# A change to a kernel

A Trainium2 kernel in Tile. Each change is traced through the code before it is run; then its result is given, and at the end why.

## The inputs

From the reference program:

~~~python
D_MODEL = 2048
BATCH = 1
SEQ = 256
DEPTH = 2
DEC_BATCH = 8
DEC_SEQ = 8
PAST_LEN = 2048
PAGE_SIZE = 128
N_MEM = 256
MEM_HEADS = 4
MEM_WIDTH = D_MODEL // 4
MEM_HEAD_DIM = MEM_WIDTH // MEM_HEADS
TOKEN_WIDTH = D_MODEL - MEM_WIDTH
CONV_WIDTH = 3
WINDOW = 128
HEAD_DIM = 64
N_HEADS = TOKEN_WIDTH // HEAD_DIM
N_KV_HEADS = 4
GROUP = N_HEADS // N_KV_HEADS
KV_WIDTH = N_KV_HEADS * HEAD_DIM
D_FF = ((8 * D_MODEL + 3 * 256 - 1) // (3 * 256)) * 256
N_CONV_LAYERS = (DEPTH + 1) // 2
N_ATTN_LAYERS = DEPTH // 2
EPS = 1e-6
kernel_name = "hybrid_conv_swa_sink_memxattn_decoder_step"
_drawn_inputs = setup_inputs
def setup_inputs(seed: int = 0) -> dict:
    key = jax.random.key(seed)
    ks = jax.random.split(key, 24)
    f32 = jnp.float32
    nrm = lambda k, shape, scale: jax.random.normal(k, shape, f32) * scale
    gain = lambda k, shape: 1.0 + 0.01 * jax.random.normal(k, shape, f32)
    d = D_MODEL
    return {
        "x_prompt": nrm(ks[0], (BATCH, SEQ, d), 1.0),
        "x_sample": nrm(ks[1], (DEC_BATCH, DEC_SEQ, d), 1.0),
        "mem_prompt": nrm(ks[2], (BATCH, N_MEM, d), 1.0),
        "state_conv": nrm(ks[3], (N_CONV_LAYERS, DEC_BATCH, CONV_WIDTH - 1, TOKEN_WIDTH), 1.0),
        "cache_win_k": nrm(ks[4], (N_ATTN_LAYERS, DEC_BATCH, WINDOW, N_KV_HEADS, HEAD_DIM), 1.0),
        "cache_win_v": nrm(ks[5], (N_ATTN_LAYERS, DEC_BATCH, WINDOW, N_KV_HEADS, HEAD_DIM), 1.0),
        "cache_mem_k": nrm(ks[6], (DEPTH, DEC_BATCH, N_MEM, MEM_HEADS, MEM_HEAD_DIM), 1.0),
        "cache_mem_v": nrm(ks[7], (DEPTH, DEC_BATCH, N_MEM, MEM_HEADS, MEM_HEAD_DIM), 1.0),
        "norm_mix": gain(ks[8], (DEPTH, d)),
        "norm_mem": gain(ks[9], (DEPTH, d)),
        "w_mem_kv": nrm(ks[10], (DEPTH, d, 2 * MEM_WIDTH), d ** -0.5),
        "norm_ffn": gain(ks[11], (DEPTH, d)),
        "w_gate": nrm(ks[12], (DEPTH, d, D_FF), d ** -0.5),
        "w_up": nrm(ks[13], (DEPTH, d, D_FF), d ** -0.5),
        "w_down": nrm(ks[14], (DEPTH, D_FF, d), D_FF ** -0.5),
        "conv_w_in": nrm(ks[15], (N_CONV_LAYERS, d, 3 * TOKEN_WIDTH + MEM_WIDTH), d ** -0.5),
        "conv_w": nrm(ks[16], (N_CONV_LAYERS, CONV_WIDTH, TOKEN_WIDTH), CONV_WIDTH ** -0.5),
        "conv_w_out": nrm(ks[17], (N_CONV_LAYERS, TOKEN_WIDTH + MEM_WIDTH, d), (TOKEN_WIDTH + MEM_WIDTH) ** -0.5),
        "attn_w_in": nrm(ks[18], (N_ATTN_LAYERS, d, TOKEN_WIDTH + 2 * KV_WIDTH + MEM_WIDTH), d ** -0.5),
        "attn_sinks": nrm(ks[19], (N_ATTN_LAYERS, N_HEADS), 0.5),
        "attn_w_out": nrm(ks[20], (N_ATTN_LAYERS, TOKEN_WIDTH + MEM_WIDTH, d), (TOKEN_WIDTH + MEM_WIDTH) ** -0.5),
        "norm_final": gain(ks[21], (d,)),
    }
def setup_inputs(seed=0):
    import zlib
    import numpy as np
    out = dict(_drawn_inputs(seed))
    spreads = {}
    factors = {'norm_mix': 3.512,
     'norm_mem': 31.459,
     'norm_ffn': 27.669,
     'attn_sinks': 64.0,
     'norm_final': 30.404,
     'cache_mem_k': 4.026,
     'cache_mem_v': 3.916}
    for name, (base, spread) in spreads.items():
        noise = np.random.default_rng([zlib.crc32(name.encode()), seed]).standard_normal(out[name].shape)
        drawn = base * np.exp(spread * noise) if base else spread * noise
        out[name] = __import__('jax').numpy.asarray(drawn.astype(out[name].dtype))
    for name, factor in factors.items():
        out[name] = (out[name] * factor).astype(out[name].dtype)
    return out
~~~

## The kernel

This version passes the check below.

~~~python
from contextlib import ExitStack
import numpy as np
import concourse.bass as bass
import concourse.tile as tile
from concourse import mybir
from concourse._compat import with_exitstack
F32 = mybir.dt.float32
F32R = mybir.dt.float32r
AF = mybir.ActivationFunctionType
ALU = mybir.AluOpType
AX = mybir.AxisListType
PSUM = bass.MemoryType.PSUM
P = 128
D = 2048
KT = D // P
TP = 256
TS = 64
T = TP + TS
NB = 8
NM = 256
MH = 4
TW = 1536
NT = TW // P
DFF = 5632
FT = DFF // P
PARTS = (15, 15, 14)
CH = 8
SUB = 4
EPS = 1e-6
NEG = -3.0e38
MIXED = [NT + h for h in range(MH)] + list(range(NT))
OUT_K = ((MIXED,), (MIXED[:10], MIXED[10:]))
def _stream_order():
    order = []
    for i in (1, 0):
        order += [("w_mem_kv", i, k, n) for k in range(KT) for n in range(MH)]
        order += [("w_mem_kv", i, k, MH + n) for k in range(KT) for n in range(MH)]
    conv_n = [3 * NT + h for h in range(MH)]
    for j in range(NT):
        conv_n += [NT + j, 2 * NT + j, j]
    attn_n = list(range(NT, NT + 8)) + list(range(NT))
    for i in range(2):
        w_in, w_out, ns = (("conv_w_in", "conv_w_out", conv_n), ("attn_w_in", "attn_w_out", attn_n))[i]
        order += [(w_in, 0, k, n) for n in ns for k in range(KT)]
        for ks in OUT_K[i]:
            order += [(w_out, 0, k, n) for n in range(KT) for k in ks]
        f0 = 0
        for np_ in PARTS:
            for j in range(f0, f0 + np_):
                order += [("w_gate", i, k, j) for k in range(KT)]
                order += [("w_up", i, k, j) for k in range(KT)]
            order += [("w_down", i, k, n) for n in range(KT) for k in range(f0, f0 + np_)]
            f0 += np_
    return order
ORDER = _stream_order()
NCH = len(ORDER) // CH
assert NCH * CH == len(ORDER)
HEADS = [(12 * p + t, 12 * p + 6 + t) for p in range(2) for t in range(6)]
@with_exitstack
def decoder_kernel(ctx, tc, I, O):
    nc = tc.nc
    wraw = ctx.enter_context(tc.tile_pool(name="wraw", bufs=4))
    whl = ctx.enter_context(tc.tile_pool(name="whl", bufs=6))
    big = ctx.enter_context(tc.tile_pool(name="big", bufs=1))
    cst = ctx.enter_context(tc.tile_pool(name="cst", bufs=1))
    wk = ctx.enter_context(tc.tile_pool(name="wk", bufs=2))
    sm = ctx.enter_context(tc.tile_pool(name="sm", bufs=4))
    mm = ctx.enter_context(tc.tile_pool(name="mm", bufs=3, space=PSUM))
    at = ctx.enter_context(tc.tile_pool(name="at", bufs=5, space=PSUM))
    dram = ctx.enter_context(tc.tile_pool(name="dram", bufs=1, space=bass.MemoryType.DRAM))
    raws, ready = {}, {}
    state = {"raw": 0, "next": 0, "at": 0, "step": 0, "units": 2}
    behind, due = {}, {}
    def fetch(upto):
        while state["raw"] < min(upto, NCH):
            c = state["raw"]
            raws[c] = wraw.tile([P, CH * P], F32, tag="raw", name=f"raw{c}")
            if c:
                ins = nc.sync.dma_start(raws[c], I["w"][c])
            else:
                nc.sync.dma_start(raws[c][:, :SUB * P], I["w"][c][:, :SUB * P])
                load_memory(0, 1)
                ins = nc.sync.dma_start(raws[c][:, SUB * P:], I["w"][c][:, SUB * P:])
            state["raw"] += 1
            if c in behind:
                with tc.issue_after(ins.ins):
                    behind.pop(c)()
    def prepare(upto):
        while state["next"] < min(upto, NCH * CH // SUB):
            g = state["next"]
            c, o = g * SUB // CH, g * SUB % CH * P
            fetch(c + 1)
            part = raws[c][:, o:o + SUB * P]
            hi = whl.tile([P, SUB * P], F32R, tag="hi", name=f"hi{g}")
            lo = whl.tile([P, SUB * P], F32R, tag="lo", name=f"lo{g}")
            nc.scalar.activation(hi, part, AF.Copy)
            nc.vector.tensor_tensor(lo, part, hi.bitcast(F32), ALU.subtract)
            ready[g] = (hi, lo)
            state["next"] += 1
            if g * SUB % CH == 0 and c in due:
                due.pop(c)()
    AHEAD = 4
    def weights(what, n=1):
        i = state["at"]
        assert ORDER[i][0] == what
        state["at"] = i + n
        g = i // SUB
        prepare(g + AHEAD)
        for old in [k for k in ready if k < g]:
            del ready[old]
        hi, lo = ready[g]
        s = slice((i % SUB) * P, (i % SUB + n) * P)
        return hi[:, s], lo[:, s]
    def load(name, shape, eng=nc.gpsimd):
        t = cst.tile(shape, F32, tag=name, name=name)
        eng.dma_start(t, I[name])
        return t
    ones = cst.tile([P, P], F32, tag="ones", name="ones")
    nc.vector.memset(ones, 1.0)
    eps = cst.tile([P, 1], F32, tag="eps", name="eps")
    nc.vector.memset(eps, EPS)
    gains = load("gains", [P, 7 * KT], nc.scalar)
    mem = big.tile([P, KT, NM], F32, tag="xl", name="mem")
    x = big.tile([P, KT, T], F32, tag="x", name="x")
    cmask = cst.tile([P, 384 + 136 + P + 4], F32, tag="cmask", name="cmask")
    mask_p = cmask[:, 0:384]
    mask_s = cmask[:, 384:520]
    ident = cmask[:, 520:648]
    own4 = cmask[:, 648:652]
    convw = cst.tile([P, NT * 3], F32, tag="convw", name="convw")
    cstate = cst.tile([P, NT, NB, 2], F32, tag="cstate", name="cstate")
    sinkp = cst.tile([P, NT, 2], F32, tag="sinkp", name="sinkp")
    sinks = cst.tile([P, 2], F32, tag="sinks", name="sinks")
    def load_memory(k0, k1):
        nc.sync.dma_start(mem[:, k0:k1], I["memT"][:, k0:k1])
    def load_x(k):
        nc.sync.dma_start(x[:, k:k + 4], I["xT"][:, k:k + 4])
    def load_rest():
        for t, name in ((cmask, "cmask"), (convw, "convw"), (cstate, "cstate"), (sinkp, "sinkp"), (sinks, "sinks")):
            nc.sync.dma_start(t, I[name])
    cached = {}
    def load_cached(i, h, which):
        if h == MH:
            i, h = i + 1, 0
        if i < 2:
            cached[which, i, h] = []
            for g in range(2):
                t = wk.tile([P, 4, NM], F32, tag="ca", name=f"{which}{i}_{h}_{g}", bufs=4)
                nc.sync.dma_start(t, I[which][i, h, :, 4 * g:4 * g + 4])
                cached[which, i, h].append(t)
    behind[0] = lambda: (load_memory(1, 2), load_memory(2, 4))
    for c in range(1, 7):
        behind[c] = lambda c=c: load_memory(2 * c + 2, 2 * c + 4)
    rowsq = cst.tile([P, 5, 2], F32, tag="rowsq", name="rowsq")
    def load_rows(j):
        piece = wk.tile([P, 4, NM], F32, tag="ca", name=f"rows{j}", bufs=4)
        flat = piece.rearrange("p a b -> p (a b)")
        nc.sync.dma_start(flat, I["rows"][j // 2, :, j % 2 * (D // 2):(j % 2 + 1) * (D // 2)])
        def square():
            nc.scalar.activation(flat, flat, AF.Square, accum_out=rowsq[:, j // 2, j % 2:j % 2 + 1])
        return square
    def rows_behind(c, j):
        def issue():
            due[c + 1] = load_rows(j)
        behind[c] = issue
    for j in range(4):
        rows_behind(8 + j, j)
    behind[12] = load_rest
    for c in range(4):
        behind[13 + 2 * c] = lambda c=c: load_x(4 * c)
    for j in range(4, 10):
        rows_behind(18 + 2 * (j - 4) if j < 6 else 16 + j, j)
    behind[29] = lambda: load_cached(0, 0, "cmk")
    behind[31] = lambda: load_cached(0, 0, "cmv")
    behind[NCH // 2] = lambda: nc.sync.dma_start(O["wk_c"], I["cwk"][:, 8:])
    behind[NCH // 2 + 8] = lambda: nc.sync.dma_start(O["wv_c"], I["cwv"][:, 8:])
    def gain(row, k):
        return gains[:, row * KT + k:row * KT + k + 1]
    def split_scaled(hi, lo, src, g):
        nc.scalar.activation(hi, src, AF.Copy, scale=g)
        nc.vector.scalar_tensor_tensor(lo, src, g, hi.bitcast(F32), ALU.mult, ALU.subtract)
    def split(hi, lo, src):
        nc.scalar.activation(hi, src, AF.Copy)
        nc.vector.tensor_tensor(lo, src, hi.bitcast(F32), ALU.subtract)
    class SumSq:
        def __init__(self, n, name):
            self.acc, self.n, self.name = None, n, name
        def add(self, src):
            if self.acc is None:
                self.acc = wk.tile([P, T], F32, tag="acc", name=f"acc_{self.name}", bufs=1)
                nc.gpsimd.tensor_tensor(self.acc[:, :self.n], src, src, ALU.mult)
            else:
                sq = wk.tile([P, T], F32, tag="sq", name=f"sq_{self.name}", bufs=2)
                nc.gpsimd.tensor_tensor(sq[:, :self.n], src, src, ALU.mult)
                nc.gpsimd.tensor_tensor(self.acc[:, :self.n], self.acc[:, :self.n], sq[:, :self.n], ALU.add)
    def rsqrt(out, total, n):
        v = wk.tile([P, T], F32, tag="sq", name="rs_v", bufs=2)[:, :n]
        r = wk.tile([P, T], F32, tag="sq", name="rs_r", bufs=2)[:, :n]
        nc.vector.tensor_scalar(v, total, 1.0 / D, EPS, ALU.mult, ALU.add)
        nc.scalar.activation(r, v, AF.Sqrt)
        nc.vector.reciprocal(r, r)
        nc.vector.tensor_tensor(v, v, r, ALU.mult)
        nc.vector.tensor_tensor(v, v, r, ALU.mult)
        nc.vector.tensor_scalar(v, v, -0.5, 1.5, ALU.mult, ALU.add)
        nc.vector.tensor_tensor(out, r, v, ALU.mult)
    def spread(out, cols, n):
        m = cols.shape[1]
        dg = wk.tile([P, m, P], F32, tag="e", name="dgs", bufs=2)
        nc.vector.tensor_tensor(dg, ident.unsqueeze(1).broadcast_to([P, m, P]), cols.unsqueeze(2).broadcast_to([P, m, P]),
                                ALU.mult)
        ps = at.tile([P, 512], F32, tag="at", name="spread")
        nc.tensor.matmul(ps[:, :n], lhsT=ones, rhs=dg.rearrange("p m q -> p (m q)")[:, :n], start=True, stop=True)
        nc.scalar.activation(out, ps[:, :n], AF.Copy)
    def row_scale(ss):
        n = ss.n
        ps = mm.tile([P, 512], F32, tag="mm", name=f"ss_{ss.name}")
        nc.tensor.matmul(ps[:, :n], lhsT=ones, rhs=ss.acc[:, :n], start=True, stop=True)
        rb = wk.tile([P, T], F32, tag="rb", name=f"rb_{ss.name}", bufs=1)
        rsqrt(rb[:, :n], ps[:, :n], n)
        return rb
    queue, running = [], []
    ROUND = 16
    def step():
        state["step"] += 1
        while queue and len(running) < state["units"]:
            g = queue.pop(0)
            running.append([g, next(g), 0])
        for u in running:
            u[2] += 1
        for kind in range(3):
            for u in list(running):
                wait, at_step, of = u[1]
                if of == kind and u[2] > wait and at_step in (None, state["step"] % ROUND):
                    try:
                        u[1] = next(u[0])
                        u[2] = 0
                    except StopIteration:
                        running.remove(u)
    def finish():
        while queue or running:
            step()
    def product(what, xh, xl, nk, ps, n=T):
        for k in range(nk):
            step()
            hi, lo = weights(what)
            nc.tensor.matmul(ps[:, :n], lhsT=hi, rhs=xh[:, k], start=(k == 0), stop=False)
            nc.tensor.matmul(ps[:, :n], lhsT=hi, rhs=xl[:, k], start=False, stop=False)
            nc.tensor.matmul(ps[:, :n], lhsT=lo, rhs=xh[:, k], start=False, stop=(k == nk - 1))
    def mm_tile(name):
        return mm.tile([P, 512], F32, tag="mm", name=name)
    def at_tile(name):
        return at.tile([P, 512], F32, tag="at", name=name)
    def w320(name, bufs=2, tag=None):
        return wk.tile([P, T], F32, tag=tag or name, name=name, bufs=bufs)
    class Norm:
        def __init__(self, row, name, scale=None):
            self.row = row
            self.ss = None if scale else SumSq(T, name)
            self.scale = scale
            self.h = big.tile([P, KT, T], F32R, tag="xh", name=f"xh_{name}")
            self.l = big.tile([P, KT, T], F32R, tag="xl", name=f"xl_{name}")
            self._rb = None
        def add(self, k):
            split_scaled(self.h[:, k], self.l[:, k], x[:, k], gain(self.row, k))
            if self.ss:
                self.ss.add(x[:, k])
        @property
        def rb(self):
            if self._rb is None:
                self._rb = row_scale(self.ss) if self.ss else self.scale()
            return self._rb
    fetch(1)
    ps = mm_tile("warm")
    for _ in range(8):
        nc.tensor.matmul(ps[:, :P], lhsT=ones, rhs=ones, start=True, stop=True)
    mem_scale = wk.tile([P, T], F32, tag="rb", name="rb_mem", bufs=1)[:, :NM]
    row_col = cst.tile([P, 5], F32, tag="memc", name="row_col")
    mhl = big.tile([P, 2 * KT, NM], F32R, tag="H", name="memhl")
    mh, ml = mhl[:, :KT], mhl[:, KT:]
    kv, kept = {}, {}
    def columns(m0, m1):
        tot = sm.tile([P, 3], F32, tag="rtot", name="rtot", bufs=1)[:, :m1 - m0]
        nc.vector.tensor_tensor(tot, rowsq[:, m0:m1, 0], rowsq[:, m0:m1, 1], ALU.add)
        rsqrt(row_col[:, m0:m1], tot, m1 - m0)
    def first_scale():
        columns(2, 5)
        rb = wk.tile([P, T], F32, tag="rb", name="rb_first", bufs=1)
        spread(rb, row_col[:, 2:5], T)
        return rb
    def keep(i, mkT, mv):
        nc.vector.tensor_tensor(mkT, mkT, mem_scale.unsqueeze(1).broadcast_to([P, MH, NM]), ALU.mult)
        nc.gpsimd.dma_start(O["mk"][i], mkT)
        kept["k"] = dram.tile([P, MH, NM], F32, tag="mkT", name="mkT_kept")
        nc.gpsimd.dma_start(kept["k"], mkT)
        kept["v"] = dram.tile([P, 2, 512], F32, tag="mv", name="mv_kept")
        nc.gpsimd.dma_start(kept["v"], mv)
    for i in (1, 0):
        pk = [at_tile(f"pk{i}_{n}") for n in range(MH)]
        for k in range(KT):
            split_scaled(mh[:, k], ml[:, k], mem[:, k], gain(2 + i, k))
            if not i and k == 2:
                spread(mem_scale, row_col[:, :2], NM)
                keep(1, mkT, mv)
            for n in range(MH):
                hi, lo = weights("w_mem_kv")
                nc.tensor.matmul(pk[n][:, :NM], lhsT=hi, rhs=mh[:, k], start=(k == 0), stop=False)
                nc.tensor.matmul(pk[n][:, :NM], lhsT=hi, rhs=ml[:, k], start=False, stop=False)
                nc.tensor.matmul(pk[n][:, :NM], lhsT=lo, rhs=mh[:, k], start=False, stop=(k == KT - 1))
        mkT = cst.tile([P, MH, NM], F32, tag="mkT", name=f"mkT{i}")
        for n in range(MH):
            if i:
                nc.scalar.activation(mkT[:, n], pk[n][:, :NM], AF.Copy)
            else:
                nc.vector.tensor_tensor(mkT[:, n], pk[n][:, :NM], mem_scale, ALU.mult)
        if not i:
            nc.gpsimd.dma_start(O["mk"][i], mkT)
            norm0 = Norm(0, "mix0", first_scale)
        pv = [mm_tile(f"pv{i}_{m}") for m in range(2)]
        for k in range(KT):
            hi, lo = weights("w_mem_kv", MH)
            for m in range(2):
                s = slice(m * P, (m + 1) * P)
                nc.tensor.matmul(pv[m], lhsT=mh[:, k, s], rhs=hi, start=(k == 0), stop=False)
                nc.tensor.matmul(pv[m], lhsT=mh[:, k, s], rhs=lo, start=False, stop=False)
                nc.tensor.matmul(pv[m], lhsT=ml[:, k, s], rhs=hi, start=False, stop=(k == KT - 1))
            if i and k == 13:
                columns(0, 2)
            if not i:
                norm0.add(k)
        mv = cst.tile([P, 2, 512], F32, tag="mv", name=f"mv{i}")
        for m in range(2):
            nc.vector.tensor_scalar_mul(mv[:, m], pv[m], row_col[:, m:m + 1])
        nc.gpsimd.dma_start(O["mv"][i], mv)
        kv[i] = mkT, mv
    MSCALE = float(P) ** -0.5
    def softmax_rows(ps, name):
        mx = sm.tile([P, 2], F32, tag="c_mx", name=f"mx_{name}")
        nc.vector.tensor_reduce(mx, ps.rearrange("p (b m) -> p b m", b=2), AX.X, ALU.max)
        nm = sm.tile([P, 2], F32, tag="c_nm", name=f"nm_{name}")
        nc.vector.tensor_scalar_mul(nm, mx, -MSCALE)
        e = wk.tile([P, 2, NM], F32, tag="e", name=f"e_{name}", bufs=2)
        tot = sm.tile([P, 2], F32, tag="c_tot", name=f"tot_{name}")
        for b in range(2):
            nc.scalar.activation(e[:, b], ps[:, b * NM:(b + 1) * NM], AF.Exp, bias=nm[:, b:b + 1], scale=MSCALE,
                                 accum_out=tot[:, b:b + 1])
        nc.vector.reciprocal(tot, tot)
        for b in range(2):
            nc.vector.tensor_scalar_mul(e[:, b], e[:, b], tot[:, b:b + 1])
        return e
    def transposed(e, name):
        ps = at_tile(f"pT_{name}")
        for m in range(2):
            for b in range(2):
                nc.tensor.transpose(ps[:, m * NM + b * P:m * NM + (b + 1) * P], e[:, b, m * P:(m + 1) * P], ident)
        pT = wk.tile([P, 2, NM], F32, tag="pT", name=f"pTs_{name}", bufs=2)
        nc.scalar.activation(pT, ps.rearrange("p (m q) -> p m q", m=2), AF.Copy)
        return pT
    def cross_attention(i, h, q, mxh, mxl):
        mkT, mv = kv[i]
        yield 2, 4, 1
        ck = cached.pop(("cmk", i, h))
        sp = at_tile(f"s_{i}_{h}")
        for b in range(2):
            nc.tensor.matmul(sp[:, b * NM:(b + 1) * NM], lhsT=q[:, b * P:(b + 1) * P], rhs=mkT[:, h], start=True, stop=True)
        ep = softmax_rows(sp, f"p{i}_{h}")
        yield -1, None, 2
        ss = at_tile(f"ss_{i}_{h}")
        for b in range(NB):
            c, g = b % 4, b // 4
            nc.tensor.matmul(ss[32 * c:32 * c + 32, g * NM:(g + 1) * NM], lhsT=q[:, TP + 32 * g:TP + 32 * g + 32],
                             rhs=ck[g][:, c], start=True, stop=True)
        load_cached(i, h + 1, "cmk")
        es = softmax_rows(ss, f"s{i}_{h}")
        yield 8, 13, 0
        pT = transposed(ep, f"p{i}_{h}")
        sT = transposed(es, f"s{i}_{h}")
        yield 3, 4, 1
        po = at_tile(f"o_{i}_{h}")
        for m in range(2):
            nc.tensor.matmul(po[:, :TP], lhsT=mv[:, m, h * P:(h + 1) * P], rhs=pT[:, m], start=(m == 0), stop=(m == 1))
        split(mxh[:, h, :TP], mxl[:, h, :TP], po[:, :TP])
        yield -1, None, 2
        cv = cached.pop(("cmv", i, h))
        po = at_tile(f"so_{i}_{h}")
        for g in range(2):
            for m in range(2):
                for c in range(4):
                    nc.tensor.matmul(po[32 * c:32 * c + 32, g * P:(g + 1) * P], lhsT=sT[:, m, g * P + 32 * c:g * P + 32 * c + 32],
                                     rhs=cv[g][:, c, m * P:(m + 1) * P], start=(m == 0), stop=(m == 1))
        load_cached(i, h + 1, "cmv")
        so = wk.tile([P, 2, P], F32, tag="f_u", name=f"so_{i}_{h}", bufs=2)
        nc.vector.tensor_copy(so, po[:, :2 * P].rearrange("p (g d) -> p g d", g=2))
        yield 3, 13, 0
        pt = at_tile(f"soT_{i}_{h}")
        for g in range(2):
            nc.tensor.transpose(pt[:, g * 160:g * 160 + P], so[:, g], ident)
        own = pt[:, :320].rearrange("p (g c y) -> p g c y", g=2, y=40)[:, :, :, :8]
        hs = mxh[:, h, TP:].rearrange("p (g c y) -> p g c y", g=2, y=8)
        ls = mxl[:, h, TP:].rearrange("p (g c y) -> p g c y", g=2, y=8)
        nc.scalar.activation(hs, own, AF.Copy)
        nc.vector.tensor_tensor(ls, own, hs.bitcast(F32), ALU.subtract)
    def residual(n, ps):
        nc.vector.tensor_tensor(x[:, n], x[:, n], ps[:, :T], ALU.add)
    def ffn(i, norm, after):
        f0 = 0
        for pi, npart in enumerate(PARTS):
            hid = big.tile([P, 2 * npart, T], F32R, tag="H", name=f"hid{i}_{pi}")
            hh, hl = hid[:, :npart], hid[:, npart:]
            for j in range(npart):
                pg = mm_tile(f"pg{i}_{f0 + j}")
                product("w_gate", norm.h, norm.l, KT, pg)
                rb = norm.rb
                pu = mm_tile(f"pu{i}_{f0 + j}")
                product("w_up", norm.h, norm.l, KT, pu)
                g = w320("f_g")
                nc.vector.tensor_tensor(g, pg[:, :T], rb, ALU.mult)
                s = w320("f_s")
                nc.scalar.activation(s, g, AF.Silu)
                u = w320("f_u")
                nc.vector.tensor_tensor(u, pu[:, :T], rb, ALU.mult)
                nc.vector.tensor_tensor(s, s, u, ALU.mult)
                split(hh[:, j], hl[:, j], s)
            f0 += npart
            last = f0 == FT
            for n in range(KT):
                pd = mm_tile(f"pd{i}_{pi}_{n}")
                product("w_down", hh, hl, npart, pd)
                residual(n, pd)
                if last:
                    after(n)
    def out_product(what, i, mxh, mxl, norm):
        k0 = 0
        for ks in OUT_K[i]:
            k1 = k0 + len(ks)
            for n in range(KT):
                po = mm_tile(f"po{i}_{n}_{k0}")
                product(what, mxh[:, k0:k1], mxl[:, k0:k1], k1 - k0, po)
                residual(n, po)
                if k1 == KT:
                    norm.add(n)
            finish()
            k0 = k1
    norm = norm0
    mixed = big.tile([P, 2 * KT, T], F32R, tag="H", name="mixed0")
    mxh, mxl = mixed[:, :KT], mixed[:, KT:]
    def scaled(what, norm, name, bufs, tag):
        ps = mm_tile(f"ps_{name}")
        product(what, norm.h, norm.l, KT, ps)
        t = w320(name, bufs, tag)
        nc.vector.tensor_tensor(t, ps[:, :T], norm.rb, ALU.mult)
        return t
    state["step"] = 0
    for h in range(MH):
        q = scaled("conv_w_in", norm, f"cq{h}", 2, "f_s")
        queue.append(cross_attention(0, h, q, mxh, mxl))
    tails = cst.tile([P, NT, 18], F32, tag="tails", name="tails")
    E = 2 + TP
    EW = E + NB * 10
    for j in range(NT):
        c = scaled("conv_w_in", norm, f"c{j}", 2, "f_g")
        u = scaled("conv_w_in", norm, f"u{j}", 2, "f_u")
        cbuf = wk.tile([P, 2, EW], F32, tag="e", name=f"cbuf{j}", bufs=2)
        ext, t = cbuf[:, 0], cbuf[:, 1]
        exs = ext[:, E:].rearrange("p (b y) -> p b y", y=10)
        nc.gpsimd.memset(ext[:, 0:2], 0.0)
        nc.gpsimd.tensor_copy(exs[:, :, 0:2], cstate[:, j])
        nc.vector.tensor_tensor(ext[:, 2:E], c[:, :TP], u[:, :TP], ALU.mult)
        nc.vector.tensor_tensor(exs[:, :, 2:10], c[:, TP:].rearrange("p (b y) -> p b y", y=8),
                                u[:, TP:].rearrange("p (b y) -> p b y", y=8), ALU.mult)
        n = EW - 2
        nc.scalar.activation(t[:, :n], ext[:, 0:n], AF.Copy, scale=convw[:, 3 * j:3 * j + 1])
        nc.vector.scalar_tensor_tensor(t[:, :n], ext[:, 1:1 + n], convw[:, 3 * j + 1:3 * j + 2], t[:, :n], ALU.mult, ALU.add)
        nc.vector.scalar_tensor_tensor(t[:, :n], ext[:, 2:2 + n], convw[:, 3 * j + 2:3 * j + 3], t[:, :n], ALU.mult, ALU.add)
        nc.gpsimd.tensor_copy(tails[:, j, 0:2], ext[:, TP:E])
        nc.gpsimd.tensor_copy(tails[:, j, 2:18].rearrange("p (b y) -> p b y", y=2), exs[:, :, 8:10])
        b = scaled("conv_w_in", norm, f"b{j}", 2, "f_s")
        nc.vector.tensor_tensor(b[:, :TP], b[:, :TP], t[:, :TP], ALU.mult)
        bs = b[:, TP:].rearrange("p (b y) -> p b y", y=8)
        nc.vector.tensor_tensor(bs, bs, t[:, E:EW].rearrange("p (b y) -> p b y", y=10)[:, :, 0:8], ALU.mult)
        split(mxh[:, MH + j], mxl[:, MH + j], b)
    finish()
    nc.gpsimd.dma_start(O["tails"], tails)
    kv[1] = (cst.tile([P, MH, NM], F32, tag="mkT", name="mkT_again"), cst.tile([P, 2, 512], F32, tag="mv", name="mv_again"))
    nc.gpsimd.dma_start(kv[1][0], kept["k"])
    nc.gpsimd.dma_start(kv[1][1], kept["v"])
    fnorm = Norm(4, "ffn0")
    out_product("conv_w_out", 0, mxh, mxl, fnorm)
    norm = None
    def after0(n):
        nonlocal norm
        if n == 0:
            norm = Norm(1, "mix1")
        norm.add(n)
    ffn(0, fnorm, after0)
    mixed = big.tile([P, 2 * KT, T], F32R, tag="H", name="mixed1")
    mxh, mxl = mixed[:, :KT], mixed[:, KT:]
    state["step"] = 0
    kT = wk.tile([P, 2, T], F32, tag="kT", name="kT", bufs=1)
    vT = [w320(f"vT{p}", 2, "f_u") for p in range(2)]
    for dst in ([kT[:, 0], kT[:, 1]], vT):
        for p in range(2):
            ps = mm_tile(f"kv{p}")
            product("attn_w_in", norm.h, norm.l, KT, ps)
            nc.vector.tensor_tensor(dst[p], ps[:, :T], norm.rb, ALU.mult)
    nc.gpsimd.dma_start(O["kT"], kT[:, :, P:])
    for p in range(2):
        nc.gpsimd.dma_start(O["vT"][:, p], vT[p][:, P:])
    vr = wk.tile([P, 4, 2 * P], F32, tag="vr", name="vr", bufs=1)
    for z, (c, n) in enumerate(((0, P), (P, P), (TP, 32), (TP + 32, 32))):
        ps = at_tile(f"vr{z}")
        for p in range(2):
            nc.tensor.transpose(ps[:n, p * P:(p + 1) * P], vT[p][:, c:c + n], ident)
        nc.scalar.activation(vr[:n, z], ps[:n, :2 * P], AF.Copy)
    for h in range(MH):
        q = scaled("attn_w_in", norm, f"aq{h}", 2, "f_s")
        queue.append(cross_attention(1, h, q, mxh, mxl))
    WSCALE = 64.0 ** -0.5
    HV = (slice(0, 64), slice(64, 128))
    def prompt_attention(p, t, q):
        tt = 6 * p + t
        yield 2, 4, 2
        s = wk.tile([P, 2, 384], F32, tag="e", name=f"s{tt}", bufs=2)
        for hf in range(2):
            ps = at_tile(f"as{tt}_{hf}")
            nc.tensor.matmul(ps[:, 0:P], lhsT=q[HV[hf], 0:P], rhs=kT[HV[hf], p, 0:P], start=True, stop=True)
            nc.tensor.matmul(ps[:, P:384], lhsT=q[HV[hf], P:TP], rhs=kT[HV[hf], p, 0:TP], start=True, stop=True)
            nc.vector.scalar_tensor_tensor(s[:, hf], ps[:, :384], WSCALE, mask_p, ALU.mult, ALU.add)
        mx = sm.tile([P, 2, 2], F32, tag="a_mx", name=f"amx{tt}")
        nc.vector.tensor_reduce(mx[:, :, 0], s[:, :, 0:P], AX.X, ALU.max)
        nc.vector.tensor_reduce(mx[:, :, 1], s[:, :, P:], AX.X, ALU.max)
        snk = sinkp[:, tt].unsqueeze(2).broadcast_to([P, 2, 2])
        nc.vector.tensor_tensor(mx, mx, snk, ALU.max)
        es = sm.tile([P, 2, 2], F32, tag="a_es", name=f"aes{tt}")
        nc.vector.tensor_tensor(es, snk, mx, ALU.subtract)
        nc.vector.tensor_scalar_mul(mx, mx, -1.0)
        tot = sm.tile([P, 2, 2], F32, tag="a_tot", name=f"atot{tt}")
        for hf in range(2):
            for blk, c in ((0, slice(0, P)), (1, slice(P, 384))):
                nc.scalar.activation(s[:, hf, c], s[:, hf, c], AF.Exp, bias=mx[:, hf, blk:blk + 1],
                                     accum_out=tot[:, hf, blk:blk + 1])
        nc.scalar.activation(es, es, AF.Exp)
        nc.vector.tensor_tensor(tot, tot, es, ALU.add)
        nc.vector.reciprocal(tot, tot)
        for hf in range(2):
            for blk, c in ((0, slice(0, P)), (1, slice(P, 384))):
                if hf:
                    nc.vector.tensor_scalar_mul(s[:, hf, c], s[:, hf, c], tot[:, hf, blk:blk + 1])
                else:
                    nc.scalar.activation(s[:, hf, c], s[:, hf, c], AF.Copy, scale=tot[:, hf, blk:blk + 1])
        yield 8, 4, 0
        pT = wk.tile([P, 2, 384], F32, tag="pT", name=f"apT{tt}", bufs=2)
        for hf in range(2):
            ps = at_tile(f"apT{tt}_{hf}")
            for z in range(3):
                nc.tensor.transpose(ps[:, z * P:(z + 1) * P], s[:, hf, z * P:(z + 1) * P], ident)
            if hf:
                nc.vector.tensor_copy(pT[:, hf], ps[:, :384])
            else:
                nc.scalar.activation(pT[:, hf], ps[:, :384], AF.Copy)
        yield 8, 4, 2
        po = at_tile(f"ao{tt}")
        for hf in range(2):
            g = slice(p * P + hf * 64, p * P + hf * 64 + 64)
            nc.tensor.matmul(po[HV[hf], 0:TP], lhsT=vr[:, 0, g], rhs=pT[:, hf, 0:TP], start=True, stop=False)
            nc.tensor.matmul(po[HV[hf], P:TP], lhsT=vr[:, 1, g], rhs=pT[:, hf, TP:384], start=False, stop=True)
        split(mxh[:, MH + tt, :TP], mxl[:, MH + tt, :TP], po[:, :TP])
    SW = P + 8
    def sample_attention(p, u, qS, wkc, wvc):
        yield 2, 10, 2
        s = wk.tile([P, 4, SW], F32, tag="e", name=f"bs{p}_{u}", bufs=2)
        for z in range(2):
            ps = at_tile(f"bs{p}_{u}_{z}")
            for y in range(2):
                b = 4 * u + 2 * z + y
                for hf in range(2):
                    o = ps[HV[hf], y * SW:(y + 1) * SW]
                    nc.tensor.matmul(o, lhsT=qS[HV[hf], b], rhs=wkc[HV[hf], b], start=True, stop=True)
            nc.vector.scalar_tensor_tensor(s[:, 2 * z:2 * z + 2], ps[:, :2 * SW].rearrange("p (y k) -> p y k", y=2), WSCALE,
                                           mask_s.unsqueeze(1).broadcast_to([P, 2, SW]), ALU.mult, ALU.add)
        mx = sm.tile([P, 4], F32, tag="b_mx", name=f"bmx{p}_{u}", bufs=2)
        nc.vector.tensor_reduce(mx, s, AX.X, ALU.max)
        nc.vector.tensor_scalar_max(mx, mx, sinks[:, p:p + 1])
        es = sm.tile([P, 4], F32, tag="b_es", name=f"bes{p}_{u}", bufs=2)
        nc.scalar.activation(es, mx, AF.Exp, bias=sinks[:, p:p + 1], scale=-1.0)
        nc.vector.tensor_scalar_mul(mx, mx, -1.0)
        tot = sm.tile([P, 4], F32, tag="b_tot", name=f"btot{p}_{u}", bufs=2)
        for y in range(4):
            nc.scalar.activation(s[:, y], s[:, y], AF.Exp, bias=mx[:, y:y + 1], accum_out=tot[:, y:y + 1])
        nc.vector.tensor_tensor(tot, tot, es, ALU.add)
        nc.vector.reciprocal(tot, tot)
        nc.vector.tensor_tensor(s, s, tot.unsqueeze(2).broadcast_to([P, 4, SW]), ALU.mult)
        sn = wk.tile([P, 4, 8], F32, tag="b_sn", name=f"bsn{p}_{u}", bufs=1)
        nc.vector.tensor_copy(sn, s[:, :, P:])
        yield 8, 10, 0
        pcn = wk.tile([P, 2, 4, 2, 48], F32, tag="pT", name=f"bpc{p}_{u}", bufs=2)
        pc, pn = pcn[:, 0], pcn[:32, 1]
        ps = at_tile(f"bpc{p}_{u}")
        pq = at_tile(f"bpn{p}_{u}")
        nc.tensor.transpose(pq[:32, :P], sn.rearrange("p b y -> p (b y)"), ident)
        for y in range(4):
            nc.tensor.transpose(ps[:, y * P:(y + 1) * P], s[:, y, 0:P], ident)
        for y in range(4):
            nc.vector.tensor_scalar_mul(pn[:, y], pq[:32, :P].rearrange("p (h r) -> p h r", h=2)[:, :, :48], own4[:32, y:y + 1])
        nc.scalar.activation(pc, ps.rearrange("p (y h r) -> p y h r", y=4, h=2)[:, :, :, :48], AF.Copy)
        yield 3, None, 2
        po = at_tile(f"bo{p}_{u}")
        for y in range(4):
            nc.tensor.matmul(po[:, y * 96:(y + 1) * 96], lhsT=wvc[:, 4 * u + y], rhs=pc[:, y].rearrange("p h r -> p (h r)"),
                             start=(y == 0), stop=False, skip_group_check=True)
        nc.tensor.matmul(po[:, :384], lhsT=vr[:32, 2 + u, p * P:(p + 1) * P], rhs=pn.rearrange("p y h r -> p (y h r)"),
                         start=False, stop=True, skip_group_check=True)
        c = slice(TP + 32 * u, TP + 32 * u + 32)
        out = po[:, :384].rearrange("p (b h r) -> p b h r", b=4, h=2)
        for hf in range(2):
            src = out[HV[hf], :, hf].rearrange("p b (t y) -> p b t y", t=6)
            hs = mxh[HV[hf], MH + 6 * p:MH + 6 * p + 6, c].rearrange("p t (b y) -> p b t y", y=8)
            ls = mxl[HV[hf], MH + 6 * p:MH + 6 * p + 6, c].rearrange("p t (b y) -> p b t y", y=8)
            nc.scalar.activation(hs, src, AF.Copy)
            nc.vector.tensor_tensor(ls, src, hs.bitcast(F32), ALU.subtract)
    state["units"] = 5
    for p in range(2):
        qS = wk.tile([P, NB, 64], F32, tag="qS", name=f"qS{p}", bufs=2)
        nc.gpsimd.memset(qS[:, :, 48:], 0.0)
        for t in range(6):
            ps = mm_tile(f"q{p}_{t}")
            product("attn_w_in", norm.h, norm.l, KT, ps)
            q = wk.tile([P, TP], F32, tag="f_g", name=f"qT{p}_{t}", bufs=2)
            nc.vector.tensor_tensor(q, ps[:, :TP], norm.rb[:, :TP], ALU.mult)
            nc.vector.tensor_tensor(qS[:, :, 8 * t:8 * t + 8], ps[:, TP:T].rearrange("p (b y) -> p b y", y=8),
                                    norm.rb[:, TP:].rearrange("p (b y) -> p b y", y=8), ALU.mult)
            queue.append(prompt_attention(p, t, q))
            if t == 3:
                wkc = wk.tile([P, NB, SW], F32, tag="ca", name=f"wkc{p}", bufs=4)
                nc.sync.dma_start(wkc[:, :, :P], I["cwkT"][p])
                nc.gpsimd.tensor_copy(wkc[:, :, P:], kT[:, p, TP:].rearrange("p (b y) -> p b y", y=8))
                wvc = wk.tile([P, NB, P], F32, tag="ca", name=f"wvc{p}", bufs=4)
                nc.sync.dma_start(wvc, I["cwvp"][p])
        for u in range(2):
            queue.append(sample_attention(p, u, qS, wkc, wvc))
    fnorm = Norm(5, "ffn1")
    out_product("attn_w_out", 1, mxh, mxl, fnorm)
    fin = SumSq(T, "fin")
    rr = sm.tile([P, 3], F32, tag="rr", name="rr", bufs=1)
    nc.vector.memset(rr, 0.0)
    last = wk.tile([P, T], F32, tag="sq", name="sq_last", bufs=2)
    parts = []
    def after1(n):
        if n < KT - 1:
            fin.add(x[:, n])
            ins = nc.scalar.activation(x[:, n], x[:, n], AF.Copy, scale=gain(6, n))
            if n == KT // 2:
                with tc.issue_after(ins.ins):
                    nc.scalar.activation(rr, rr, AF.Sqrt)
        else:
            nc.scalar.activation(last, x[:, n], AF.Square)
            nc.vector.tensor_scalar_mul(x[:, n], x[:, n], gain(6, n))
    ffn(1, fnorm, after1)
    ps = at_tile("fin")
    for src in (fin.acc, last):
        for m, c in enumerate((0, P, T - P)):
            nc.tensor.matmul(ps[:, 2 * m:2 * m + 2], lhsT=src[:, c:c + P], rhs=ones[:, :2], start=(src is not last and m == 0),
                             stop=(src is last and m == 2), skip_group_check=True)
    tot = ps[:, 0:6].rearrange("p (m z) -> p m z", z=2)[:, :, 0]
    v = sm.tile([P, 3], F32, tag="fin_v", name="fin_v", bufs=1)
    a = sm.tile([P, 3], F32, tag="fin_a", name="fin_a", bufs=1)
    nc.scalar.activation(rr, tot, AF.Sqrt, bias=eps, scale=1.0 / D)
    nc.vector.tensor_scalar(v, tot, 1.0 / D, EPS, ALU.mult, ALU.add)
    nc.vector.reciprocal(rr, rr)
    nc.vector.scalar_tensor_tensor(a, v, -0.5, rr, ALU.mult, ALU.mult)
    nc.vector.tensor_tensor(a, a, rr, ALU.mult)
    nc.vector.scalar_tensor_tensor(rr, a, 1.5, rr, ALU.add, ALU.mult)
    dg = wk.tile([P, 3, P], F32, tag="e", name="dg", bufs=2)
    nc.vector.tensor_tensor(dg, ident.unsqueeze(1).broadcast_to([P, 3, P]), rr.unsqueeze(2).broadcast_to([P, 3, P]), ALU.mult)
    pb = at_tile("fin_b")
    nc.tensor.matmul(pb[:, :TP], lhsT=ones, rhs=dg[:, :2].rearrange("p m q -> p (m q)"), start=True, stop=False,
                     skip_group_check=True)
    nc.tensor.matmul(pb[:, TP:T], lhsT=ones, rhs=dg[:, 2, TS:], start=False, stop=True, skip_group_check=True)
    n0 = 0
    for z, nn in enumerate((1, 2, 3, 3, 3, 2, 2)):
        xs = x[:, n0:n0 + nn]
        nc.vector.tensor_tensor(xs, xs, pb[:, :T].unsqueeze(1).broadcast_to([P, nn, T]), ALU.mult)
        (nc.scalar if z % 2 else nc.sync).dma_start(O["y"][:, n0:n0 + nn], xs)
        n0 += nn
def _tiles(w):
    k, n = w.shape
    return w.reshape(k // P, P, n // P, P).transpose(0, 2, 1, 3)
def kernel(**inputs):
    import concourse.bacc as bacc
    from concourse.bass_utils import run_bass_kernel_spmd
    a = {k: np.asarray(v) for k, v in inputs.items()}
    cols = np.concatenate([np.r_[64 * h:64 * h + 64] for pair in HEADS for h in pair])
    aw = a["attn_w_in"]
    aw = np.concatenate([aw[:, :, cols], aw[:, :, TW:]], axis=2)
    ao = a["attn_w_out"]
    ao = np.concatenate([ao[:, cols], ao[:, TW:]], axis=1)
    by = dict(a, attn_w_in=aw, attn_w_out=ao)
    tiles = {}
    w = np.empty((NCH, P, CH, P), np.float32)
    for i, (name, layer, k, n) in enumerate(ORDER):
        if (name, layer) not in tiles:
            tiles[name, layer] = _tiles(by[name][layer])
        w[i // CH, :, i % CH] = tiles[name, layer][k, n]
    def featT(m):
        return np.ascontiguousarray(m.T.reshape(-1, P, m.shape[0]).transpose(1, 0, 2))
    x_all = np.concatenate([a["x_prompt"][0], a["x_sample"].reshape(TS, D)], axis=0)
    g = np.concatenate([a["norm_mix"], a["norm_mem"], a["norm_ffn"], a["norm_final"][None]], axis=0)
    gains = np.ascontiguousarray(g.reshape(7, KT, P).transpose(2, 0, 1)).reshape(P, 7 * KT)
    convw = np.ascontiguousarray(a["conv_w"][0].reshape(3, NT, P).transpose(2, 1, 0)).reshape(P, 3 * NT)
    cstate = np.ascontiguousarray(a["state_conv"][0].reshape(NB, 2, NT, P).transpose(3, 2, 0, 1))
    order = np.array(HEADS)
    sk = a["attn_sinks"][0]
    sinkp = np.ascontiguousarray(np.broadcast_to(sk[order][None], (P, NT, 2)))
    sinks = np.zeros((P, 2), np.float32)
    for p in range(2):
        for hf in range(2):
            sinks[64 * hf:64 * hf + 48, p] = np.repeat(sk[order[6 * p:6 * p + 6, hf]], 8)
    cmk = np.ascontiguousarray(a["cache_mem_k"].transpose(0, 3, 4, 1, 2))
    cmv = np.ascontiguousarray(a["cache_mem_v"].reshape(2, NB, 2, P, MH, P).transpose(0, 4, 3, 1, 2, 5)).reshape(2, MH, P, NB, NM)
    cwk = np.ascontiguousarray(a["cache_win_k"][0].reshape(NB, P, 256))
    cwv = np.ascontiguousarray(a["cache_win_v"][0].reshape(NB, P, 256))
    cwkT = np.ascontiguousarray(cwk.reshape(NB, P, 2, P).transpose(2, 3, 0, 1))
    cwvp = np.ascontiguousarray(cwv.reshape(NB, P, 2, P).transpose(2, 1, 0, 3))
    r = np.arange(P)[:, None]
    c = np.arange(P)[None, :]
    own = np.where(c <= r, 0.0, NEG)
    prev = np.where(c > r, 0.0, NEG)
    cached = np.where(c > r % 8, 0.0, NEG)
    new = np.where(c[:, :8] <= r % 8, 0.0, NEG)
    own4 = np.where(c[:, :4] == r // 8, 1.0, 0.0)
    cmask = np.concatenate([own, prev, own, cached, new, np.eye(P), own4], axis=1).astype(np.float32)
    rows = np.zeros((5, P, D), np.float32)
    rows[:2] = a["mem_prompt"][0].reshape(2, P, D)
    rows[2:].reshape(3 * P, D)[:T] = x_all
    arrays = dict(w=w.reshape(NCH, P, CH * P), rows=rows, memT=featT(a["mem_prompt"][0]), xT=featT(x_all), gains=gains, convw=convw,
                  cstate=cstate, sinkp=sinkp, sinks=sinks, cmk=cmk, cmv=cmv, cwk=cwk, cwv=cwv, cwkT=cwkT, cwvp=cwvp,
                  cmask=cmask)
    outs = dict(y=(P, KT, T), mk=(2, P, MH, NM), mv=(2, P, 2, 512), tails=(P, NT, 18), kT=(P, 2, T - P), vT=(P, 2, T - P),
                wk_c=(NB, 120, 256), wv_c=(NB, 120, 256))
    nc = bacc.Bacc("TRN2", target_bir_lowering=False, num_devices=1)
    I = {k: nc.dram_tensor(f"in_{k}", v.shape, F32, kind="ExternalInput").ap() for k, v in arrays.items()}
    O = {k: nc.dram_tensor(f"out_{k}", s, F32, kind="ExternalOutput").ap() for k, s in outs.items()}
    with tile.TileContext(nc) as tc:
        decoder_kernel(tc, I, O)
    res = run_bass_kernel_spmd(nc, [{f"in_{k}": v for k, v in arrays.items()}], core_ids=[0]).results[0]
    o = {k: np.asarray(res[f"out_{k}"]) for k in outs}
    y = o["y"].transpose(2, 1, 0).reshape(T, D)
    mk = o["mk"].transpose(0, 3, 2, 1)
    mv = o["mv"].transpose(0, 2, 1, 3).reshape(2, NM, MH, P)
    tails = o["tails"].transpose(2, 1, 0).reshape(18, TW)
    kvT = [o[n].transpose(2, 1, 0).reshape(T - P, 4, 64) for n in ("kT", "vT")]
    win_p = [m[:P][None, None] for m in kvT]
    win_s = [np.concatenate([o[n].reshape(NB, 120, 4, 64), m[P:].reshape(NB, 8, 4, 64)], axis=1)[None]
             for n, m in zip(("wk_c", "wv_c"), kvT)]
    out = (y[:TP][None], y[TP:].reshape(NB, 8, D), tails[:2][None, None], tails[2:].reshape(1, NB, 2, TW),
           win_p[0], win_p[1], win_s[0], win_s[1], mk[:, None], mv[:, None])
    return tuple(np.ascontiguousarray(m) for m in out)
~~~

## The check

Each version is built for the chip and then run in the instruction-level simulator with its race detector on. The run must end, and the outputs must be finite and agree with the reference within bounds. A version can fail by a data race, a semaphore race, a deadlock, NaN or inf, wrong values, a read of memory that it has not written, or a refusal by the build. The simulator fills memory that was never written with NaN and refuses most reads of bytes that still belong to an earlier tile. Tile gives a tile its slot at its first write; tiles of one tag take their slots in the order in which the code first writes them, while other ready work may be reordered; a deadlock over slots is found when the kernel is built. The race detector takes semaphore waits and drains, with what follows from them, as order. Queue order serves between TensorE's matmuls and transposes, except in the row-tile case below; on another engine it does not order a compute instruction's write after an earlier compute instruction's read, whatever the distance. It also counts as data races, when nothing orders them, two engines on one PSUM bank and 32-partition quadrant, reads included; two matmuls from different row tiles of one tiling mode into one bank and quadrant; and two Pool instructions in which different Q7 cores both read or both write the same 16 partitions, the cores being counted from each operand's start partition. A wait on an engine's compute instruction covers its earlier compute instructions. Most reads of SBUF or PSUM bytes last written under another tensor's name are refused, padding included.

## Change 1, to the kernel above

~~~diff
--- before.py
+++ after.py
@@ -187,7 +187,7 @@
             self.acc, self.n, self.name = None, n, name
         def add(self, src):
             if self.acc is None:
-                self.acc = wk.tile([P, T], F32, tag="acc", name=f"acc_{self.name}", bufs=1)
+                self.acc = wk.tile([P, 3 * P], F32, tag="acc", name=f"acc_{self.name}", bufs=1)
                 nc.gpsimd.tensor_tensor(self.acc[:, :self.n], src, src, ALU.mult)
             else:
                 sq = wk.tile([P, T], F32, tag="sq", name=f"sq_{self.name}", bufs=2)
@@ -642,23 +642,26 @@
     fin = SumSq(T, "fin")
     rr = sm.tile([P, 3], F32, tag="rr", name="rr", bufs=1)
     nc.vector.memset(rr, 0.0)
-    last = wk.tile([P, T], F32, tag="sq", name="sq_last", bufs=2)
+    last = wk.tile([P, 3 * P], F32, tag="e", name="sq_last", bufs=2)
+    nc.vector.memset(last[:, T:], 0.0)
     parts = []
     def after1(n):
         if n < KT - 1:
             fin.add(x[:, n])
+            if n == 0:
+                nc.gpsimd.memset(fin.acc[:, T:], 0.0)
             ins = nc.scalar.activation(x[:, n], x[:, n], AF.Copy, scale=gain(6, n))
             if n == KT // 2:
                 with tc.issue_after(ins.ins):
                     nc.scalar.activation(rr, rr, AF.Sqrt)
         else:
-            nc.scalar.activation(last, x[:, n], AF.Square)
+            nc.scalar.activation(last[:, :T], x[:, n], AF.Square)
             nc.vector.tensor_scalar_mul(x[:, n], x[:, n], gain(6, n))
     ffn(1, fnorm, after1)
     ps = at_tile("fin")
     for src in (fin.acc, last):
-        for m, c in enumerate((0, P, T - P)):
-            nc.tensor.matmul(ps[:, 2 * m:2 * m + 2], lhsT=src[:, c:c + P], rhs=ones[:, :2], start=(src is not last and m == 0),
+        for m in range(3):
+            nc.tensor.matmul(ps[:, 2 * m:2 * m + 2], lhsT=src[:, m * P:(m + 1) * P], rhs=ones[:, :2], start=(src is not last and m == 0),
                              stop=(src is last and m == 2), skip_group_check=True)
     tot = ps[:, 0:6].rearrange("p (m z) -> p m z", z=2)[:, :, 0]
     v = sm.tile([P, 3], F32, tag="fin_v", name="fin_v", bufs=1)
@@ -669,18 +672,24 @@
     nc.vector.scalar_tensor_tensor(a, v, -0.5, rr, ALU.mult, ALU.mult)
     nc.vector.tensor_tensor(a, a, rr, ALU.mult)
     nc.vector.scalar_tensor_tensor(rr, a, 1.5, rr, ALU.add, ALU.mult)
-    dg = wk.tile([P, 3, P], F32, tag="e", name="dg", bufs=2)
-    nc.vector.tensor_tensor(dg, ident.unsqueeze(1).broadcast_to([P, 3, P]), rr.unsqueeze(2).broadcast_to([P, 3, P]), ALU.mult)
-    pb = at_tile("fin_b")
-    nc.tensor.matmul(pb[:, :TP], lhsT=ones, rhs=dg[:, :2].rearrange("p m q -> p (m q)"), start=True, stop=False,
-                     skip_group_check=True)
-    nc.tensor.matmul(pb[:, TP:T], lhsT=ones, rhs=dg[:, 2, TS:], start=False, stop=True, skip_group_check=True)
-    n0 = 0
-    for z, nn in enumerate((1, 2, 3, 3, 3, 2, 2)):
-        xs = x[:, n0:n0 + nn]
-        nc.vector.tensor_tensor(xs, xs, pb[:, :T].unsqueeze(1).broadcast_to([P, nn, T]), ALU.mult)
-        (nc.scalar if z % 2 else nc.sync).dma_start(O["y"][:, n0:n0 + nn], xs)
-        n0 += nn
+    yst = big.tile([P, 2, D], F32, tag="xh", name="yst")
+    ysm = big.tile([P, 1, D], F32, tag="xl", name="ysm")
+    pieces = [(m, c) for m in range(3) for c in range(4)]
+    for z, (m, c) in enumerate(pieces):
+        r0, n = ((0, P), (P, P), (TP, TS))[m]
+        bank = (mm_tile if z % 8 in (4, 5, 6) else at_tile)(f"yT{z}")
+        for j in range(4):
+            nc.tensor.transpose(bank[:n, j * P:(j + 1) * P], x[:, 4 * c + j, r0:r0 + n], ident)
+        out = (yst[:, m] if m < 2 else ysm[:, 0])[:n, c * 512:(c + 1) * 512]
+        if z % 2:
+            nc.scalar.activation(out, bank[:n], AF.Copy, scale=rr[:n, m:m + 1])
+        else:
+            nc.vector.tensor_scalar_mul(out, bank[:n], rr[:n, m:m + 1])
+        if z < 2:
+            nc.sync.dma_start(O["y"][r0:r0 + n, c * 512:(c + 1) * 512], out)
+        elif z % 2:
+            both = (yst[:, m] if m < 2 else ysm[:, 0])[:n, (c - 1) * 512:(c + 1) * 512]
+            nc.sync.dma_start(O["y"][r0:r0 + n, (c - 1) * 512:(c + 1) * 512], both)
 def _tiles(w):
     k, n = w.shape
     return w.reshape(k // P, P, n // P, P).transpose(0, 2, 1, 3)
@@ -734,7 +743,7 @@
     arrays = dict(w=w.reshape(NCH, P, CH * P), rows=rows, memT=featT(a["mem_prompt"][0]), xT=featT(x_all), gains=gains, convw=convw,
                   cstate=cstate, sinkp=sinkp, sinks=sinks, cmk=cmk, cmv=cmv, cwk=cwk, cwv=cwv, cwkT=cwkT, cwvp=cwvp,
                   cmask=cmask)
-    outs = dict(y=(P, KT, T), mk=(2, P, MH, NM), mv=(2, P, 2, 512), tails=(P, NT, 18), kT=(P, 2, T - P), vT=(P, 2, T - P),
+    outs = dict(y=(T, D), mk=(2, P, MH, NM), mv=(2, P, 2, 512), tails=(P, NT, 18), kT=(P, 2, T - P), vT=(P, 2, T - P),
                 wk_c=(NB, 120, 256), wv_c=(NB, 120, 256))
     nc = bacc.Bacc("TRN2", target_bir_lowering=False, num_devices=1)
     I = {k: nc.dram_tensor(f"in_{k}", v.shape, F32, kind="ExternalInput").ap() for k, v in arrays.items()}
@@ -743,7 +752,7 @@
         decoder_kernel(tc, I, O)
     res = run_bass_kernel_spmd(nc, [{f"in_{k}": v for k, v in arrays.items()}], core_ids=[0]).results[0]
     o = {k: np.asarray(res[f"out_{k}"]) for k in outs}
-    y = o["y"].transpose(2, 1, 0).reshape(T, D)
+    y = o["y"]
     mk = o["mk"].transpose(0, 3, 2, 1)
     mv = o["mv"].transpose(0, 2, 1, 3).reshape(2, NM, MH, P)
     tails = o["tails"].transpose(2, 1, 0).reshape(18, TW)
~~~

### Trace

1. The diff, hunk by hunk.
- Hunk 1: `SumSq.acc` (tag "acc", bufs=1) grows from [P, 320] to [P, 384].
- Hunk 2: `last` moves from tag "sq" to tag "e" (bufs=2) and becomes [P, 384]. A VectorE memset of `last[:, T:]` is added before `ffn(1, ...)`, and a GpSimd memset of `fin.acc[:, T:]` at n == 0. The final sums take columns 0:128, 128:256 and 256:384 instead of 0, 128, 192.
- Hunk 3: `dg`, `pb` and the old stores go. New tiles are `yst` (tag "xh") and `ysm` (tag "xl"). Twelve pieces each take a PSUM tile from "at" or "mm", four transposes of `x` and a scaled evacuation, with a store at z = 0 and at every odd z.
- Hunks 4 and 5: `O["y"]` becomes (320, 2048), and the host transpose is dropped.

2. Space. "acc" grows from 320×4 = 1280 to 384×4 = 1536 bytes per partition. `last` is 1536 bytes, and the "e" slot already holds `s` of [P, 2, 384], 3072 bytes. `yst` is 2×2048×4 = 16384 bytes and `ysm` 8192, against the 16×320×4 = 20480 of the "xh" and "xl" slots. The only growth is 256 bytes. PSUM stays at 3 + 5 banks.

3. Other users of `acc`. `add` writes `self.acc[:, :self.n]` and `row_scale` reads `rhs=ss.acc[:, :n]` with n = 320. For "ffn0", "mix1" and "ffn1" columns 320:384 are never read. Only `fin.acc` is read beyond 320.

4. Does the early memset of `last` block a slot of "e"? `last` is now first written just after `out_product("attn_w_out", ...)`, and it stays live until the final matmuls. The earlier "e" tiles are the `s` tiles of the attention generators. `out_product` ends each pass with `finish()`, so every reader of those tiles is issued before the memset. After it, `ffn` uses "H", "f_g", "f_s", "f_u" and "mm", and "raw", "hi" and "lo" for the weights; `norm.rb` adds "rb" and "sq" through `row_scale` and `rsqrt`; `fin.add` uses "acc" and "sq". The one later "e" tile, `dg`, is removed. Nothing queues behind `last`, so no cycle forms.

5. Who writes what the final matmuls read?
- `last[:, 320:384]`: the VectorE memset. `last[:, :320]`: the `Square` at n = 15.
- `fin.acc[:, :320]`: `fin.add(x[:, 0])` creates the tile and writes it, and n = 1..14 accumulate. `fin.acc[:, 320:384]`: the memset placed directly after that first `add`, so `fin.acc` is not None there.
- `after(n)` runs only under `if last:` inside `ffn`, a local name there, so n == 0 occurs once.
All 384 columns of both tiles are written under their own names before the read.

6. The GpSimd neighbours of the new memset. Before it stands the product into `acc[:, :320]`; after it `sq = src*src`, then `acc[:, :320] += sq`. The Trainium skill, "GPSIMD Engine Reference", warns that consecutive Pool instructions are no barrier between Q7 cores, the hazard being partitions that a different core wrote. All these operands start at partition 0 and span 128, so core k handles partitions 16k..16k+15 in each. The memset's columns are also disjoint from the others. That closes the suspicion.

7. The "fin" accumulation. Six matmuls go into columns 0:2, 2:4, 4:6 of one bank, with `start` only for `fin.acc`, m = 0. Each `lhsT` has 128 columns, so all four quadrants are written. The Trainium skill, "PSUM — Partial Sum Buffer", states that the first-matmul flag clears the written-bits of the whole bank in the quadrants written, and that a later matmul overwrites where the bit is clear and adds where it is set. So m = 1, 2 overwrite and the three `last` matmuls add. For m = 2, partition q holds token 256 + q for q < 64 and a sum of zeros for q ≥ 64.

8. Are the padded rows finite? tot = 0 gives v = 1e-6, sqrt = 1e-3, rr = 1000. Then a = −0.5 × 1e-6 × 1000 × 1000 = −0.5, and rr = (−0.5 + 1.5) × 1000 = 1000. No NaN or inf arises, and these rows are not used: m = 2 reads `rr[:64, 2:3]`.

9. The piece loop by hand.
- z = 0: m 0, c 0, "at"; transposes of `x[:, 0..3, 0:128]`; VectorE writes `yst[:, 0, 0:512]`; store to rows 0:128, columns 0:512.
- z = 1: c 1, "at"; ScalarE; store of columns 512:1024.
- z = 2: c 2, VectorE, no store. z = 3: c 3, ScalarE, `both` = columns 1024:2048.
- z = 4, 5, 6: m 1, "mm"; z = 5 stores 0:1024. z = 7: "at", stores 1024:2048, rows 128:256.
- z = 8..11: z % 8 = 0..3, "at"; r0 = 256, n = 64; z = 9 and 11 store both halves of rows 256:320 from `ysm[:64, 0]`.
Every element of `O["y"]` is stored once, and each `both` reads two pieces already written.

10. Values. `x[p, k, t]` is feature 128k + p of token t. The transpose of `x[:, 4c + j, r0:r0 + n]` puts token r0 + q on partition q and feature 128(4c + j) + p at bank column 128j + p, which lands at output column 512c + 128j + p = 128(4c + j) + p. The gain was applied in `after1` for all 16 k. The scale `rr[q, m]` belongs to token 128m + q, which equals r0 + q for r0 = 0, 128, 256. Host slicing `y[:TP]` and `y[TP:]` fits (320, 2048).

11. Operand legality. The transposes read fp32 SBUF and write fp32 PSUM; for n = 64 the output is 64 partitions × 128 columns from partition 0, with the full 128-row `ident`. All contract over partitions 0..127, so no two row tiles meet in a bank. The four column blocks fill all 512 columns of `bank[:n]` before the read. Each evacuation has one PSUM tensor input and an SBUF pointer scalar starting at partition 0. The stores read SBUF only.

12. PSUM slots and collisions. "at" has five slots: `ps` ("fin") and z = 0..3 fill them, though each first waits for its earlier occupant, all released in attention. Evacuations need `rr`, which needs only the "fin" matmuls. TensorE issues those before the transposes in the code. Were the transposes of early columns scheduled first, z = 0..3 would take four slots, and "fin" is written before them in tag order regardless. z = 7 reuses the slot of "fin" after ScalarE and VectorE have read `tot`; z = 8..11 wait for evacuations 0..3. For "mm", z = 4..6 follow the last `pd` tiles in tag order, and those are released by `residual`. Each bank has one reading engine, and Tile orders it after the transposes.

13. "xh" and "xl" (bufs=1). `yst` and `ysm` wait for the release of `fnorm.h` and `fnorm.l`, last read by the `w_gate` and `w_up` products of part 3, which precede the down products that `rr` depends on. The new tiles are read only where written under their own names. VectorE and ScalarE write disjoint columns, and Tile makes each paired store wait on both.

14. Removed block. It carried the in-place scaling of `x`, reads of `pb` and the ScalarE-queue stores. No remaining access relied on those waits: the transposes depend on the writes of `x` in `after1` directly.

15. Weighing. No fault is traced. The riskiest new access is the m = 2 matmul reading columns 320:384 of `fin.acc` and `last`, closed by `nc.gpsimd.memset(fin.acc[:, T:], 0.0)` and `nc.vector.memset(last[:, T:], 0.0)`. The 256 added bytes are a small residual risk at build. The version is expected to pass.

Verdict before the run: it passes the check (chance of passing: 85 in 100).

### Result

The version passed the check. It also gave the right result on a Trainium2 chip.

## Why change 1 passed

A near version read memory that it had not written, or went out of bounds:

~~~text
RuntimeError: Attempt to read data for psum tensor fin_28877 (id: 539) accessed memory that's potentially conflicting with
  - bpc1_1_18101 (line 252, id: 368)
~~~

From that version to this one:

~~~diff
--- before.py
+++ after.py
@@ -188,5 +188,5 @@
         def add(self, src):
             if self.acc is None:
-                self.acc = wk.tile([P, T], F32, tag="acc", name=f"acc_{self.name}", bufs=1)
+                self.acc = wk.tile([P, 3 * P], F32, tag="acc", name=f"acc_{self.name}", bufs=1)
                 nc.gpsimd.tensor_tensor(self.acc[:, :self.n], src, src, ALU.mult)
             else:
@@ -643,9 +643,12 @@
     rr = sm.tile([P, 3], F32, tag="rr", name="rr", bufs=1)
     nc.vector.memset(rr, 0.0)
-    last = wk.tile([P, T], F32, tag="sq", name="sq_last", bufs=2)
+    last = wk.tile([P, 3 * P], F32, tag="e", name="sq_last", bufs=2)
+    nc.vector.memset(last[:, T:], 0.0)
     parts = []
     def after1(n):
         if n < KT - 1:
             fin.add(x[:, n])
+            if n == 0:
+                nc.gpsimd.memset(fin.acc[:, T:], 0.0)
             ins = nc.scalar.activation(x[:, n], x[:, n], AF.Copy, scale=gain(6, n))
             if n == KT // 2:
@@ -653,11 +656,11 @@
                     nc.scalar.activation(rr, rr, AF.Sqrt)
         else:
-            nc.scalar.activation(last, x[:, n], AF.Square)
+            nc.scalar.activation(last[:, :T], x[:, n], AF.Square)
             nc.vector.tensor_scalar_mul(x[:, n], x[:, n], gain(6, n))
     ffn(1, fnorm, after1)
     ps = at_tile("fin")
     for src in (fin.acc, last):
-        for m, (c, n) in enumerate(((0, P), (P, P), (TP, TS))):
-            nc.tensor.matmul(ps[:n, 2 * m:2 * m + 2], lhsT=src[:, c:c + n], rhs=ones[:, :2], start=(src is not last and m == 0),
+        for m in range(3):
+            nc.tensor.matmul(ps[:, 2 * m:2 * m + 2], lhsT=src[:, m * P:(m + 1) * P], rhs=ones[:, :2], start=(src is not last and m == 0),
                              stop=(src is last and m == 2), skip_group_check=True)
     tot = ps[:, 0:6].rearrange("p (m z) -> p m z", z=2)[:, :, 0]
~~~

The weakest place is `tot = ps[:, 0:6]...`, which ScalarE and VectorE read over all 128 partitions of the "fin" tile, although the third token block has only `TS` = 64 tokens. In the near version that block was `ps[:n, 2 * m:2 * m + 2]` with n = 64, so partitions 64..127 of columns 4:6 were never written under the name "fin". The message names that tile, `fin_28877`, and the earlier occupant, `bpc1_1_18101`, an "at" tile of `sample_attention` whose four transposes fill the whole bank. The reading instruction is not named, but the only reads of that tile are the two of `tot`. The rule is the check's: most reads of bytes last written under another tensor's name are refused.

This version writes `ps[:, 2 * m:2 * m + 2]` on all 128 partitions from `src[:, m * P:(m + 1) * P]`. For m = 2 that reads columns 256:384, and `nc.vector.memset(last[:, T:], 0.0)` and `nc.gpsimd.memset(fin.acc[:, T:], 0.0)` write 320:384 first. The kernel before the change was protected by the window at `T - P` = 192, also 128 wide. The stale values of the near version would reach only rows 64..127 of `rr[:, 2]`, which `rr[:n, m:m + 1]` leaves unread; no chip run of that version is shown.

The trace in hindsight. Steps 5 and 7 decided it: all 384 columns are written, and each 128-column `lhsT` writes all four quadrants, though no step states outright that `tot` needs all 128 partitions written. Step 12 is false in "Each bank has one reading engine": that holds for the twelve `yT` tiles, while the "fin" bank is read by two, ScalarE (`AF.Sqrt`) and VectorE (`tensor_scalar`), which Tile serialises. Step 4 leaves out the other tiles of tag "e", which are `e` of `softmax_rows`, `cbuf` and `dgs`; their readers are issued before the memset too, so its conclusion holds. The space doubt in step 15 rested on a total that step 2 never formed; the build accepted the 256 added bytes, which settles it.

To carry over. When a change makes one block of a matmul output narrower than 128 partitions, compare the partitions written with those of every later read of that PSUM tile. If the stationary operand is padded instead, check that the padded columns are written under the operand's own name first.
